# A change to a kernel

A Trainium2 kernel in Tile. Each change is traced through the code before it is run; then its result is given, and at the end why.

## The inputs

From the reference program:

~~~python
D_MODEL = 1024
BATCH = 1
SEQ = 4096
DEPTH = 1
MEM_LEN = 256
EPS = 1e-6
LRU_WIDTH = D_MODEL
LRU_HEADS = 8
LRU_HEAD_DIM = LRU_WIDTH // LRU_HEADS
CONV_WIDTH = 4
LRU_C = 8.0
GLA_HEADS = 4
GLA_DV = D_MODEL // 8
GLA_DK = GLA_DV // 2
GLA_V_WIDTH = GLA_HEADS * GLA_DV
GLA_K_WIDTH = GLA_HEADS * GLA_DK
GLA_RANK = 16
GLA_TAU = 16.0
GLA_CHUNK = 64
XA_HEADS = 4
XA_HEAD_DIM = D_MODEL // 8
XA_WIDTH = XA_HEADS * XA_HEAD_DIM
MIX_WIDTH = LRU_WIDTH + GLA_V_WIDTH + XA_WIDTH
IN_SIZES = (LRU_WIDTH, GLA_K_WIDTH, GLA_K_WIDTH, GLA_V_WIDTH, GLA_RANK, XA_WIDTH, MIX_WIDTH)
IN_WIDTH = LRU_WIDTH + 2 * GLA_K_WIDTH + GLA_V_WIDTH + GLA_RANK + XA_WIDTH + MIX_WIDTH
kernel_name = "hybrid_rglru_gla_memxattn_parallel_heads"
_first_inputs = setup_inputs
_narrow_inputs = setup_inputs
~~~

The reference program's inputs, by name, type and shape:

~~~text
x: float32 [1, 4096, 1024]
mem: float32 [1, 256, 1024]
norm_g: float32 [1, 1024]
mem_norm_g: float32 [1, 1024]
w_in: float32 [1, 1024, 4624]
conv_w: float32 [1, 4, 1024]
conv_b: float32 [1, 1024]
lru_w_a: float32 [1, 8, 128, 128]
lru_b_a: float32 [1, 8, 128]
lru_w_i: float32 [1, 8, 128, 128]
lru_b_i: float32 [1, 8, 128]
lru_lambda: float32 [1, 1024]
gla_w_g2: float32 [1, 16, 256]
gla_b_g: float32 [1, 256]
gla_norm_g: float32 [1, 512]
w_mem_kv: float32 [1, 1024, 1024]
w_out: float32 [1, 2048, 1024]
final_norm_g: float32 [1024]
~~~

## The kernel

This version passes the check below.

~~~python
import math
from contextlib import ExitStack
import concourse.bass as bass
import concourse.tile as tile
from concourse import bass_utils, mybir
from concourse.masks import make_identity, make_upper_triangular
from concourse._compat import with_exitstack
F32 = mybir.dt.float32
F32R = mybir.dt.float32r
BF16 = mybir.dt.bfloat16
U32 = mybir.dt.uint32
AF = mybir.ActivationFunctionType
ALU = mybir.AluOpType
AX = mybir.AxisListType
PSUM = bass.MemoryType.PSUM
DRAM = bass.MemoryType.DRAM
P = 128
D = 1024
KT = 8
UNIT = 512
NU = 2
BLK = UNIT * NU
NSUB = BLK // P
EPS = 1e-6
LW = 1152
C_CW, C_CB, C_BA, C_BI, C_LAM, C_BG, C_GN, C_NG, C_MG = 0, 32, 40, 48, 56, 64, 66, 70, 78
NPRM = 86
VW = 272
@with_exitstack
def hybrid_layer(ctx: ExitStack, tc: tile.TileContext, x, x_t, mem, mem_t, final_g,
                 w_lru, w_v0, w_oth, w_g2, w_mem, w_out, prm, out):
    nc = tc.nc
    T = x.shape[0]
    nblk = T // BLK
    ntb = T // P
    dram = ctx.enter_context(tc.tile_pool(name="dram", bufs=1, space=DRAM))
    y_ds = [dram.tile([NSUB, P, 16, P], F32, name=f"y_d{b}", tag=f"y_d{b}") for b in range(nblk)]
    ps = ctx.enter_context(tc.tile_pool(name="ps", bufs=4, space=PSUM))
    cst = ctx.enter_context(tc.tile_pool(name="cst", bufs=1))
    small = ctx.enter_context(tc.tile_pool(name="small", bufs=4))
    def acc(name):
        return ps.tile([P, 512], F32, tag="acc", name=name)
    def aux(name):
        return ps.tile([P, 512], F32, tag="aux", name=name)
    ident = cst.tile([P, P], F32, name="ident")
    make_identity(nc, ident)
    mhalf = cst.tile([P, 4], F32, name="mhalf")
    nc.gpsimd.memset(mhalf, -0.5)
    prm_sb = cst.tile([P, NPRM], F32, name="prm_sb")
    def col(c, n=1):
        return prm_sb[:, c:c + n]
    def rstd_of(ss, n, cols, tag, eng=None):
        ms = small.tile([P, cols], F32, tag=tag + "m", name=tag + "m")
        (eng or nc.gpsimd).tensor_scalar(out=ms, in0=ss, scalar1=1.0 / n, scalar2=EPS, op0=ALU.mult, op1=ALU.add)
        r = small.tile([P, cols], F32, tag=tag + "r", name=tag + "r")
        nc.gpsimd.tensor_tensor(out=r, in0=ms, in1=mhalf[:, :cols], op=ALU.pow)
        return r
    def mm3(o, w_hi, w_lo, r_hi, r_lo, start, stop):
        nc.tensor.matmul(o, w_hi, r_hi, start=start, stop=False)
        nc.tensor.matmul(o, w_hi, r_lo, start=False, stop=False)
        nc.tensor.matmul(o, w_lo, r_hi, start=False, stop=stop)
    hp = ctx.enter_context(tc.tile_pool(name="hp", bufs=2))
    p1 = ExitStack()
    c1 = p1.enter_context(tc.tile_pool(name="c1", bufs=1))
    xp = p1.enter_context(tc.tile_pool(name="xp", bufs=1))
    wp = p1.enter_context(tc.tile_pool(name="wp", bufs=2))
    wk = p1.enter_context(tc.tile_pool(name="wk", bufs=2))
    wk1 = p1.enter_context(tc.tile_pool(name="wk1", bufs=1))
    active = []
    def tick():
        for g in list(active):
            if next(g, None) is None:
                active.remove(g)
    def spawn(g):
        active.append(g)
    def big(tag, dt=F32):
        return wk.tile([P, BLK], dt, tag=tag, name=tag)
    def one(tag, dt=F32, w=512):
        return wk1.tile([P, w], dt, tag=tag, name=tag)
    def load_group(srcs, width):
        hi = wp.tile([P, 2, LW], F32R, tag="whi", name="whi")
        lo = wp.tile([P, 2, LW], F32R, tag="wlo", name="wlo")
        for i, s in enumerate(srcs):
            raw = wp.tile([P, LW], F32, tag="raw", name="raw")
            nc.sync.dma_start(out=raw[:, :width], in_=s)
            nc.scalar.copy(out=hi[:, i, :width], in_=raw[:, :width])
            nc.vector.tensor_tensor(out=lo[:, i, :width], in0=raw[:, :width],
                                    in1=hi.bitcast(F32)[:, i, :width], op=ALU.subtract)
        return hi, lo
    def proj(o, wg, i, h, n=UNIT):
        hi, lo = wg
        hh, hl = h
        for kt in range(KT):
            s = slice(kt * P, (kt + 1) * P)
            mm3(o, hi[:, i, s], lo[:, i, s], hh[:, kt, :n], hl[:, kt, :n], kt == 0, kt == KT - 1)
    def prep_gen(src, src_t, tok0, n, c_g, hsel, spare=None, lean=False):
        w = n * P
        nk = D // w
        t = slice(tok0 * P, tok0 * P + w)
        pend = []
        def load(i):
            xt = big(spare[i % len(spare)]) if lean else xp.tile([P, D], F32, tag="xt", name="xt", bufs=2)
            xt = xt.rearrange("p (k t) -> p k t", t=w)
            nc.sync.dma_start(out=xt, in_=src_t[i * nk * P:(i + 1) * nk * P, t].rearrange("(k p) t -> p k t", p=P))
            pend.append(xt)
        if lean:
            for i in range(KT // nk):
                load(i)
            sq = xp.tile([P, D], F32, tag="x", name="sqs")[:, :w]
            for i in range(KT // nk):
                for k in range(nk):
                    if i + k == 0:
                        nc.scalar.activation(out=sq, in_=pend[i][:, k], func=AF.Square)
                        continue
                    s2 = wk.tile([P, w], F32, tag="t2", name="s2")
                    nc.scalar.activation(out=s2, in_=pend[i][:, k], func=AF.Square)
                    nc.vector.tensor_tensor(out=sq, in0=sq, in1=s2, op=ALU.add)
            ss = aux("ss")[:, :n]
            for c in range(n):
                nc.tensor.matmul(ss[:, c:c + 1], sq[:, c * P:(c + 1) * P], ones[:, 0:1], start=True, stop=True)
        else:
            ss = small.tile([P, n], F32, tag="xss", name="xss", bufs=3)
            for c in range(n):
                xr = big(spare[c % len(spare)]) if spare else xp.tile([P, D], F32, tag="x", name="x")
                nc.sync.dma_start(out=xr, in_=src[(tok0 + c) * P:(tok0 + c + 1) * P, :])
                junk = wk.tile([P, D], BF16, tag="t2", name="junk")
                nc.scalar.activation(out=junk, in_=xr, func=AF.Square, accum_out=ss[:, c:c + 1])
        r = rstd_of(ss, D, n, "x", nc.vector if lean else nc.gpsimd)
        yield 1
        if not lean:
            for i in range(2):
                load(i)
        yield 1
        pr = aux("rb")
        for c in range(n):
            nc.tensor.transpose(out=pr[:, c * P:(c + 1) * P], in_=r[:, c:c + 1].broadcast_to([P, P]),
                                identity=ident)
        rb = xp.tile([P, w], F32, tag="rb", name="rb")
        nc.scalar.copy(out=rb, in_=pr[:, :w])
        hh = hp.tile([P, KT, UNIT], F32R, tag="hh", name="hh")
        hl = hp.tile([P, KT, UNIT], F32R, tag="hl", name="hl")
        hsel((hh, hl))
        for i in range(KT // nk):
            xt = pend.pop(0)
            for k in range(nk):
                kt = i * nk + k
                nc.vector.scalar_tensor_tensor(out=xt[:, k], in0=xt[:, k], scalar=col(c_g + kt), in1=rb,
                                               op0=ALU.mult, op1=ALU.mult)
                nc.scalar.copy(out=hh[:, kt, :w], in_=xt[:, k])
                nc.vector.tensor_tensor(out=hl[:, kt, :w], in0=xt[:, k], in1=hh.bitcast(F32)[:, kt, :w],
                                        op=ALU.subtract)
            if not lean and i + 2 < KT // nk:
                load(i + 2)
            yield 1
    hsel = {}
    def prep_x(b, u):
        kw = {}
        if b == 0:
            kw = dict(spare=("r", "a") if u == 0 else ("sg", "i"))
        return prep_gen(x, x_t, (b * NU + u) * 4, 4, C_NG, lambda h: hsel.__setitem__((b, u), h), **kw)
    ones = c1.tile([P, P], F32, name="ones")
    nc.gpsimd.memset(ones, 1.0)
    mem_prep = prep_gen(mem, mem_t, 0, 2, C_MG, lambda h: hsel.__setitem__("m", h), ("sg", "i"))
    next(mem_prep)
    nc.sync.dma_start(out=prm_sb, in_=prm)
    wm = [load_group([w_mem[0], w_mem[1]], 1024)]
    next(mem_prep)
    for _ in mem_prep:
        pass
    hm = hsel["m"]
    wm.append(load_group([w_mem[2], w_mem[3]], 1024))
    pending = [prep_x(0, 0), prep_x(0, 1)]
    cmask = c1.tile([P, P], F32, name="cmask")
    make_upper_triangular(nc, cmask)
    attm = []
    for i in range(4):
        t = c1.tile([P, 2, P], F32, name=f"attm{i}")
        nc.gpsimd.memset(t, 0.0)
        attm.append(t)
    qzt = []
    for i in range(2):
        t = c1.tile([P, 4, 2, P], F32, name=f"qz{i}")
        nc.gpsimd.memset(t, 0.0)
        qzt.append(t)
    halo = cst.tile([P, 8, 3], F32, name="halo")
    nc.gpsimd.memset(halo, 0.0)
    hst = cst.tile([P, 8], F32, name="hst")
    nc.gpsimd.memset(hst, 0.0)
    s_st = []
    for p in range(2):
        t = c1.tile([P, P], F32, name=f"s_st{p}")
        nc.gpsimd.memset(t, 0.0)
        s_st.append(t)
    lam = col(C_LAM, 8)
    sc = cst.tile([P, 8, 8], F32, name="sc")
    e_ = sc[:, 0, :]
    nc.scalar.activation(out=e_, in_=lam, func=AF.Abs)
    nc.scalar.activation(out=e_, in_=e_, func=AF.Exp, scale=-1.0)
    d_ = sc[:, 1, :]
    nc.gpsimd.tensor_scalar(out=d_, in0=e_, scalar1=2.0, scalar2=None, op0=ALU.add)
    nc.vector.reciprocal(out=d_, in_=d_)
    s_ = sc[:, 2, :]
    nc.gpsimd.tensor_tensor(out=s_, in0=e_, in1=d_, op=ALU.mult)
    s2_ = sc[:, 3, :]
    nc.gpsimd.tensor_tensor(out=s2_, in0=s_, in1=s_, op=ALU.mult)
    q_ = sc[:, 4, :]
    nc.gpsimd.tensor_scalar(out=q_, in0=s2_, scalar1=1.0 / 19, scalar2=1.0 / 17, op0=ALU.mult, op1=ALU.add)
    for n in (15, 13, 11, 9, 7, 5, 3, 1):
        nc.gpsimd.tensor_tensor(out=q_, in0=q_, in1=s2_, op=ALU.mult)
        nc.gpsimd.tensor_scalar(out=q_, in0=q_, scalar1=1.0 / n, scalar2=None, op0=ALU.add)
    nc.gpsimd.tensor_tensor(out=q_, in0=q_, in1=s_, op=ALU.mult)
    m_ = sc[:, 5, :]
    nc.gpsimd.tensor_scalar(out=m_, in0=lam, scalar1=-1.0, scalar2=0.0, op0=ALU.mult, op1=ALU.max)
    c4 = cst.tile([P, 8], F32, name="c4")
    nc.gpsimd.tensor_scalar(out=q_, in0=q_, scalar1=2.0, scalar2=None, op0=ALU.mult)
    nc.gpsimd.tensor_tensor(out=c4, in0=q_, in1=m_, op=ALU.add)
    nc.gpsimd.tensor_scalar(out=c4, in0=c4, scalar1=4.0, scalar2=None, op0=ALU.mult)
    c4n = cst.tile([P, 8], F32, name="c4n")
    nc.gpsimd.tensor_scalar(out=c4n, in0=c4, scalar1=-1.0, scalar2=None, op0=ALU.mult)
    nba = cst.tile([P, 8], F32, name="nba")
    nc.gpsimd.tensor_scalar(out=nba, in0=col(C_BA, 8), scalar1=-1.0, scalar2=None, op0=ALU.mult)
    hbi = cst.tile([P, 8], F32, name="hbi")
    nc.gpsimd.tensor_scalar(out=hbi, in0=col(C_BI, 8), scalar1=0.5, scalar2=None, op0=ALU.mult)
    hgn = cst.tile([P, 4], F32, name="hgn")
    nc.gpsimd.tensor_scalar(out=hgn, in0=col(C_GN, 4), scalar1=0.5, scalar2=None, op0=ALU.mult)
    nbg = c1.tile([P, 2], F32, name="nbg")
    nc.gpsimd.tensor_scalar(out=nbg, in0=col(C_BG, 2), scalar1=-1.0, scalar2=None, op0=ALU.mult)
    gt = c1.tile([P, 4, 96], F32, name="gt")
    nc.gpsimd.memset(gt, 0.0)
    w2raw = wk1.tile([96, 256], F32, tag="ulo", name="w2raw")
    nc.sync.dma_start(out=w2raw, in_=w_g2)
    w2 = c1.tile([96, 256], F32R, name="w2")
    nc.scalar.copy(out=w2, in_=w2raw)
    nc.vector.tensor_tensor(out=w2[32:64, :], in0=w2raw[32:64, :], in1=w2.bitcast(F32)[32:64, :], op=ALU.subtract)
    km_hi = c1.tile([P, 4, 256], F32R, name="km_hi")
    km_lo = c1.tile([P, 4, 256], F32R, name="km_lo")
    vm_hi = c1.tile([P, 2, 512], F32R, name="vm_hi")
    vm_lo = c1.tile([P, 2, 512], F32R, name="vm_lo")
    def usl(u):
        return slice(u * UNIT, (u + 1) * UNIT)
    def silu_gate(wg, i, h, sg, u):
        g = acc("gate")
        proj(g, wg, i, h)
        def post():
            nc.scalar.activation(out=sg[:, usl(u)], in_=g, func=AF.Tanh, scale=0.5)
            nc.vector.scalar_tensor_tensor(out=sg[:, usl(u)], in0=sg[:, usl(u)], scalar=1.0, in1=g,
                                           op0=ALU.add, op1=ALU.mult)
            yield 1
        spawn(post())
    def store_y(b, ct, y):
        nc.sync.dma_start(out=y_ds[b][:, :, ct, :].rearrange("s p t -> p s t"),
                          in_=y.rearrange("p (s t) -> p s t", t=P))
    class Group:
        def __init__(self, b, j, wg):
            self.b, self.j, self.wg = b, j, wg
            self.setup()
        def setup(self):
            pass
    class Lru(Group):
        def setup(self):
            self.sg = self.rr = None
            self.eager = self.b == nblk - 1 and self.j >= 6
        def unit(self, u, h):
            wg = self.wg
            o = acc("u")
            proj(o, wg, 0, h)
            spawn(self.post(u, o))
            yield 1
            if self.sg is None:
                self.sg = big("sg")
            silu_gate(wg, 1, h, self.sg, u)
            yield 1
        def post(self, u, o):
            b, j, (hi, lo) = self.b, self.j, self.wg
            uc = wk.tile([P, UNIT], F32, tag="uc", name="uc")
            nc.scalar.activation(out=uc, in_=o, func=AF.Identity, scale=col(C_CW + 24 + j), bias=col(C_CB + j))
            for d in range(1, 4):
                w = col(C_CW + (3 - d) * 8 + j)
                nc.vector.scalar_tensor_tensor(out=uc[:, d:UNIT], in0=o[:, 0:UNIT - d], scalar=w,
                                               in1=uc[:, d:UNIT], op0=ALU.mult, op1=ALU.add)
                nc.vector.scalar_tensor_tensor(out=uc[:, 0:d], in0=halo[:, j, 3 - d:3], scalar=w,
                                               in1=uc[:, 0:d], op0=ALU.mult, op1=ALU.add)
            nc.vector.tensor_copy(out=halo[:, j, :], in_=o[:, UNIT - 3:UNIT])
            uhi, ulo = one("uhi", F32R), one("ulo", F32R)
            nc.scalar.copy(out=uhi, in_=uc)
            nc.vector.tensor_tensor(out=ulo, in0=uc, in1=uhi.bitcast(F32), op=ALU.subtract)
            yield 1
            yield 1
            if self.rr is None:
                self.rr, self.ii, self.aa = big("r"), big("i"), big("a")
            rr, ii, aa, sg = self.rr, self.ii, self.aa, self.sg
            pr, pi = aux("pr"), aux("pi")
            mm3(pr, hi[:, 0, 1024:1152], lo[:, 0, 1024:1152], uhi, ulo, True, True)
            mm3(pi, hi[:, 1, 1024:1152], lo[:, 1, 1024:1152], uhi, ulo, True, True)
            nc.scalar.activation(out=rr[:, usl(u)], in_=pr, func=AF.Abs, bias=col(C_BA + j))
            nc.scalar.activation(out=aa[:, usl(u)], in_=pr, func=AF.Relu, scale=-1.0, bias=nba[:, j:j + 1])
            nc.scalar.activation(out=ii[:, usl(u)], in_=pi, func=AF.Tanh, scale=0.5, bias=hbi[:, j:j + 1])
            nc.vector.scalar_tensor_tensor(out=ii[:, usl(u)], in0=ii[:, usl(u)], scalar=1.0, in1=uc,
                                           op0=ALU.add, op1=ALU.mult)
            if u < NU - 1 and not self.eager:
                return
            yield 1
            yield 1
            w = usl(u) if self.eager else slice(0, BLK)
            nc.scalar.activation(out=rr[:, w], in_=rr[:, w], func=AF.Tanh, scale=0.5)
            nc.scalar.activation(out=aa[:, w], in_=aa[:, w], func=AF.Exp, scale=-1.0)
            nc.vector.scalar_tensor_tensor(out=rr[:, w], in0=rr[:, w], scalar=1.0, in1=aa[:, w],
                                           op0=ALU.add, op1=ALU.mult)
            nc.scalar.activation(out=aa[:, w], in_=rr[:, w], func=AF.Exp, scale=c4n[:, j:j + 1])
            nc.scalar.activation(out=rr[:, w], in_=rr[:, w], func=AF.Tanh, scale=c4[:, j:j + 1])
            for v in range(NU):
                if self.eager and v != u:
                    continue
                a2 = wk.tile([P, UNIT], F32, tag="t2", name="a2")
                nc.scalar.activation(out=a2, in_=aa[:, usl(v)], func=AF.Square)
                nc.vector.scalar_tensor_tensor(out=rr[:, usl(v)], in0=a2, scalar=1.0, in1=rr[:, usl(v)],
                                               op0=ALU.add, op1=ALU.mult)
            nc.scalar.activation(out=rr[:, w], in_=rr[:, w], func=AF.Sqrt, scale=0.0625)
            nc.vector.tensor_tensor(out=ii[:, w], in0=ii[:, w], in1=rr[:, w], op=ALU.mult)
            nc.vector.tensor_tensor_scan(out=ii[:, w], data0=aa[:, w], data1=ii[:, w], initial=hst[:, j:j + 1],
                                         op0=ALU.mult, op1=ALU.add)
            nc.vector.tensor_copy(out=hst[:, j:j + 1], in_=ii[:, w.stop - 1:w.stop])
            nc.vector.tensor_tensor(out=ii[:, w], in0=ii[:, w], in1=sg[:, w], op=ALU.mult)
            if u == NU - 1:
                store_y(b, j, ii)
            yield 1
    class Xa(Group):
        def setup(self):
            self.sg = None
        def unit(self, u, h):
            wg = self.wg
            o = acc("q")
            proj(o, wg, 0, h)
            spawn(self.post(u, o))
            yield 1
            if self.sg is None:
                self.sg = big("sg")
            silu_gate(wg, 1, h, self.sg, u)
            yield 1
        def post(self, u, o):
            j = self.j
            SC = P ** -0.5
            qhi, qlo = one("uhi", F32R), one("ulo", F32R)
            nc.scalar.copy(out=qhi, in_=o)
            nc.vector.tensor_tensor(out=qlo, in0=o, in1=qhi.bitcast(F32), op=ALU.subtract)
            yield 1
            pts = []
            for c2 in range(2):
                sp = aux("sp").rearrange("p (c m) -> p c m", c=2)
                for c in range(2):
                    t = slice((2 * c2 + c) * P, (2 * c2 + c + 1) * P)
                    nc.tensor.matmul(sp[:, c, :], qhi[:, t], km_hi[:, j, :], start=True, stop=False)
                    nc.tensor.matmul(sp[:, c, :], qhi[:, t], km_lo[:, j, :], start=False, stop=False)
                    nc.tensor.matmul(sp[:, c, :], qlo[:, t], km_hi[:, j, :], start=False, stop=True)
                nm = small.tile([P, 2], F32, tag="nm", name="nm")
                nc.vector.tensor_reduce(out=nm, in_=sp, op=ALU.max, axis=AX.X)
                nc.vector.tensor_scalar(out=nm, in0=nm, scalar1=-SC, scalar2=None, op0=ALU.mult)
                pe = wk.tile([P, 2, 256], F32, tag="t2", name="pe")
                sm = small.tile([P, 2], F32, tag="sm", name="sm")
                for c in range(2):
                    nc.scalar.activation(out=pe[:, c, :], in_=sp[:, c, :], func=AF.Exp, scale=SC,
                                         bias=nm[:, c:c + 1], accum_out=sm[:, c:c + 1])
                nc.vector.reciprocal(out=sm, in_=sm)
                for c in range(2):
                    nc.vector.tensor_scalar(out=pe[:, c, :], in0=pe[:, c, :], scalar1=sm[:, c:c + 1],
                                            scalar2=0.5, op0=ALU.mult, op1=ALU.mult)
                pts.append(pe)
            yield 1
            yield 1
            phi = wk.tile([P, 2, UNIT], F32R, tag="r", name="phi")
            plo = wk.tile([P, 2, UNIT], F32R, tag="a", name="plo")
            for m in range(2):
                pt = aux("pT")
                for c in range(4):
                    nc.tensor.transpose(out=pt[:, c * P:(c + 1) * P],
                                        in_=pts[c // 2][:, c % 2, m * P:(m + 1) * P], identity=ident)
                nc.scalar.copy(out=phi[:, m, :], in_=pt)
                nc.vector.tensor_tensor(out=plo[:, m, :], in0=pt, in1=phi.bitcast(F32)[:, m, :], op=ALU.subtract)
            yield 1
            ov = aux("ov")
            d = slice(j * P, (j + 1) * P)
            for m in range(2):
                mm3(ov, vm_hi[:, m, d], vm_lo[:, m, d], phi[:, m, :], plo[:, m, :], m == 0, m == 1)
            sg = self.sg
            nc.vector.tensor_tensor(out=sg[:, usl(u)], in0=ov, in1=sg[:, usl(u)], op=ALU.mult)
            if u == NU - 1:
                store_y(self.b, 12 + j, sg)
            yield 1
    gla = [{}, {}]
    gla_lr = {}
    class GlaV(Group):
        def setup(self):
            gla[self.j].clear()
            gla[self.j]["v"] = [None, None]
            if self.j == 0:
                gla_lr["gr"] = xp.tile([96, BLK], F32R, tag="glr", name="glr")
        def unit(self, u, h):
            hi, lo = self.wg
            lr = self.j == 0
            w = VW if lr else 256
            vt = wk.tile([P, 4, 256], F32, tag="ra"[u], name="v")
            gla[self.j]["v"][u] = vt
            for c2 in range(2):
                for c in (2 * c2, 2 * c2 + 1):
                    o = acc("vp")[:, :w]
                    t = slice(c * P, (c + 1) * P)
                    for kt in range(KT):
                        s = slice((kt % 4) * w, (kt % 4 + 1) * w)
                        wh, wl = hi[:, kt // 4, s], lo[:, kt // 4, s]
                        hh, hl = h[0][:, kt, t], h[1][:, kt, t]
                        nc.tensor.matmul(o, hh, wh, start=kt == 0, stop=False)
                        nc.tensor.matmul(o, hh, wl, start=False, stop=False)
                        nc.tensor.matmul(o, hl, wh, start=False, stop=kt == KT - 1)
                    nc.scalar.copy(out=vt[:, c, :], in_=o[:, 0:256])
                    if lr:
                        nc.vector.tensor_copy(out=gt[:, c, :].rearrange("p (r n) -> p r n", r=3)[:, :, 0:16],
                                              in_=o[:, 256:VW].unsqueeze(1).broadcast_to([P, 3, 16]))
                if lr and c2 == 1:
                    spawn(self.low_rank(u))
                yield 1
        def low_rank(self, u):
            yield 1
            gr = gla_lr["gr"]
            o = aux("gp")
            for c in range(4):
                nc.tensor.transpose(out=o[0:96, c * P:(c + 1) * P], in_=gt[:, c, :], identity=ident)
            nc.scalar.copy(out=gr[:, usl(u)], in_=o[0:96, :])
            nc.vector.tensor_tensor(out=gr[64:96, usl(u)], in0=o[64:96, :],
                                    in1=gr.bitcast(F32)[64:96, usl(u)], op=ALU.subtract)
            yield 1
            if u == NU - 1:
                gla[0]["dec"] = gla_decay(0)
                yield 1
    class GlaG(Group):
        def setup(self):
            gla[self.j]["sg"] = [None, None]
        def unit(self, u, h):
            sgs = gla[self.j]["sg"]
            for hd in range(2):
                if sgs[hd] is None:
                    sgs[hd] = big("sg")
                silu_gate(self.wg, hd, h, sgs[hd], u)
                yield 1
    def gla_decay(p):
        gr = gla_lr["gr"]
        az, rl = big("r"), big("a")
        for u in range(NU):
            z = aux("z")
            nc.tensor.matmul(z, w2[:, p * P:(p + 1) * P], gr[:, usl(u)], start=True, stop=True)
            nc.scalar.activation(out=az[:, usl(u)], in_=z, func=AF.Abs, bias=col(C_BG + p))
            nc.scalar.activation(out=rl[:, usl(u)], in_=z, func=AF.Relu, scale=-1.0, bias=nbg[:, p:p + 1])
        nc.scalar.activation(out=az, in_=az, func=AF.Exp, scale=-1.0)
        nc.scalar.activation(out=az, in_=az, func=AF.Ln, bias=1.0)
        nc.vector.tensor_tensor(out=rl, in0=rl, in1=az, op=ALU.add)
        for s in range(NSUB):
            t = slice(s * P, (s + 1) * P)
            nc.vector.tensor_tensor_scan(out=az[:, t], data0=ones, data1=rl[:, t], initial=0.0,
                                         op0=ALU.mult, op1=ALU.add)
        v3 = lambda t: t.rearrange("p (s t) -> p s t", t=P)
        mid = v3(az)[:, :, 63:64]
        em = small.tile([P, NSUB], F32, tag="em", name="em", bufs=2)
        nc.scalar.activation(out=em.unsqueeze(2), in_=mid, func=AF.Exp, scale=-1.0 / 16)
        nc.vector.tensor_tensor(out=v3(rl), in0=v3(az), in1=mid.broadcast_to([P, NSUB, P]), op=ALU.subtract)
        nc.scalar.activation(out=az, in_=rl, func=AF.Exp, scale=-1.0 / 16)
        nc.scalar.activation(out=rl, in_=rl, func=AF.Exp, scale=1.0 / 16)
        fs = small.tile([P, NSUB], F32, tag="fs", name="fs", bufs=2)
        e2 = v3(az)[:, :, 127:128]
        nc.vector.tensor_tensor(out=fs[:, 0:NSUB - 1].unsqueeze(2), in0=e2[:, 0:NSUB - 1, :],
                                in1=em[:, 1:NSUB].unsqueeze(2), op=ALU.mult)
        nc.vector.tensor_copy(out=fs[:, NSUB - 1:NSUB], in_=e2[:, NSUB - 1, :])
        st = s_st[p]
        nc.vector.tensor_scalar(out=st, in0=st, scalar1=em[:, 0:1], scalar2=None, op0=ALU.mult)
        return az, rl, fs
    class GlaQ(Group):
        def unit(self, u, h):
            g = gla[self.j]
            if "dec" not in g:
                g["dec"] = gla_decay(self.j)
            ep, em_, fs = g["dec"]
            qz = qzt[u]
            o = acc("q")
            proj(o, self.wg, 0, h)
            o3 = o.rearrange("p (s t) -> p s t", t=P)
            ep3 = ep[:, usl(u)].rearrange("p (s t) -> p s t", t=P)
            for hd in range(2):
                r = slice(hd * 64, hd * 64 + 64)
                nc.vector.scalar_tensor_tensor(out=qz[r, :, hd, :], in0=o3[r], scalar=0.125, in1=ep3[r],
                                               op0=ALU.mult, op1=ALU.mult)
            yield 1
            o = acc("k")
            proj(o, self.wg, 1, h)
            spawn(self.post(u, o))
            yield 1
        def post(self, u, o):
            p = self.j
            g = gla[p]
            ep, em_, fs = g["dec"]
            vt, sgs, qz = g["v"][u], g["sg"], qzt[u]
            kd = wk.tile([P, UNIT], F32, tag="uc", name="kd")
            nc.vector.tensor_tensor(out=kd, in0=o, in1=em_[:, usl(u)], op=ALU.mult)
            yield 1
            yield 1
            def att(c2):
                pa = aux("pa").rearrange("p (c a t) -> p c a t", c=2, a=2)
                for c in range(2):
                    s = 2 * c2 + c
                    nc.tensor.matmul(pa[:, c], kd[:, s * P:(s + 1) * P], qz[:, s], start=True, stop=True)
                for c in range(2):
                    nc.vector.copy_predicated(attm[2 * c2 + c],
                                              cmask.bitcast(U32).unsqueeze(1).broadcast_to([P, 2, P]), pa[:, c])
            pk = aux("pk")
            for s in range(4):
                nc.tensor.transpose(out=pk[:, s * P:(s + 1) * P], in_=kd[:, s * P:(s + 1) * P], identity=ident)
            kt_ = wk.tile([P, UNIT], F32, tag="t2", name="ktk")
            nc.scalar.copy(out=kt_, in_=pk)
            att(0)
            yield 1
            att(1)
            pkv = aux("pkv").rearrange("p (s d) -> p s d", d=P)
            for s in range(4):
                for hd in range(2):
                    r = slice(hd * 64, hd * 64 + 64)
                    nc.tensor.matmul(pkv[r, s, :], kt_[:, s * P + hd * 64:s * P + hd * 64 + 64],
                                     vt[:, s, hd * P:(hd + 1) * P], start=True, stop=True)
            sts = [s_st[p]] + [small.tile([P, P], F32, tag="st", name="st", bufs=3) for _ in range(3)]
            def advance(s, dst):
                sub = u * 4 + s
                nc.vector.tensor_tensor(out=dst, in0=sts[s], in1=pkv[:, s, :], op=ALU.add)
                nc.vector.tensor_scalar(out=dst, in0=dst, scalar1=fs[:, sub:sub + 1], scalar2=None, op0=ALU.mult)
            for s in range(3):
                advance(s, sts[s + 1])
            yield 1
            on = big("i").rearrange("p (a d) -> p a d", d=P)
            for c2 in range(2):
                po = aux("po").rearrange("p (a d) -> p a d", d=P)
                for c in range(2):
                    s = 2 * c2 + c
                    for hd in range(2):
                        nc.tensor.matmul(po[:, 2 * c + hd, :], qz[:, s, hd, :], sts[s], start=True, stop=False)
                        nc.tensor.matmul(po[:, 2 * c + hd, :], attm[s][:, hd, :], vt[:, s, hd * P:(hd + 1) * P],
                                         start=False, stop=True)
                if c2 == 0:
                    advance(3, s_st[p])
                sq = wk.tile([P, 4, P], F32, tag="t2", name="sq")
                nc.scalar.activation(out=sq, in_=po, func=AF.Square)
                ss = small.tile([P, 4], F32, tag="oss", name="oss")
                nc.vector.tensor_reduce(out=ss, in_=sq, op=ALU.add, axis=AX.X)
                r = rstd_of(ss, P, 4, "o")
                nc.vector.tensor_tensor(out=on[:, 4 * c2:4 * c2 + 4, :], in0=po, in1=r.unsqueeze(2).broadcast_to([P, 4, P]), op=ALU.mult)
            yield 1
            for hd in range(2):
                pt = aux("pt")
                for s in range(4):
                    nc.tensor.transpose(out=pt[:, s * P:(s + 1) * P], in_=on[:, 2 * s + hd, :],
                                        identity=ident)
                sg = sgs[hd]
                nc.vector.tensor_tensor(out=sg[:, usl(u)], in0=pt, in1=sg[:, usl(u)], op=ALU.mult)
                if u == NU - 1:
                    store_y(self.b, 8 + 2 * p + hd, sg)
            yield 1
    kinds = {"L": Lru, "X": Xa, "V": GlaV, "G": GlaG, "Q": GlaQ}
    def srcs(k, n):
        if k == "L":
            return [w_lru[n, 0], w_lru[n, 1]], LW
        if k == "V" and n == 0:
            return [w_v0[0], w_v0[1]], 4 * VW
        i = 6 + n if k == "X" else 3 * n + "VGQ".index(k)
        return [w_oth[i, 0], w_oth[i, 1]], 1024
    def parse(t):
        return [[(g[0], int(g[1])) for g in e.split("+")] for e in t.split()]
    orders = [parse("V0+G0 Q0 L0 L1 X0 L2 L3 X1 L4 V1 G1 Q1 L5 X2 L6 X3+L7")] * (nblk - 1)
    orders.append(parse("V0+G0 Q0 L0 L1 X0 L2 L3 X1 L4 V1 G1 Q1 X2 L5 X3 L6+L7"))
    flat = [(b, k, n) for b in range(nblk) for e in orders[b] for k, n in e]
    loaded = {}
    def load_next(i):
        if i < len(flat) and i not in loaded:
            loaded[i] = load_group(*srcs(*flat[i][1:]))
    def mem_post(ct, o):
        if ct < 4:
            nc.scalar.copy(out=km_hi[:, ct, :], in_=o[:, :256])
            nc.vector.tensor_tensor(out=km_lo[:, ct, :], in0=o[:, :256],
                                    in1=km_hi.bitcast(F32)[:, ct, :], op=ALU.subtract)
            return
        j = ct - 4
        vt = one("uhi")
        nc.scalar.copy(out=vt[:, :256], in_=o[:, :256])
        yield 1
        pv = aux("pv").rearrange("p (m d) -> p m d", d=P)
        for m in range(2):
            nc.tensor.transpose(out=pv[:, m, :], in_=vt[:, m * P:(m + 1) * P], identity=ident)
        dst = (slice(None), slice(0, 2), slice(j * P, (j + 1) * P))
        nc.scalar.copy(out=vm_hi[dst], in_=pv[:, 0:2, :])
        nc.vector.tensor_tensor(out=vm_lo[dst], in0=pv[:, 0:2, :], in1=vm_hi.bitcast(F32)[dst],
                                op=ALU.subtract)
        yield 1
    for g in range(4):
        if 0 < g < 3:
            wm.append(load_group([w_mem[2 * g + 2], w_mem[2 * g + 3]], 1024))
            if g == 1:
                next(pending[0])
                next(pending[0])
                spawn(pending[0])
        elif g == 3:
            load_next(0)
            next(pending[1])
        for i in range(2):
            o = acc("mkv")
            proj(o[:, :256], wm[g], i, hm, n=256)
            spawn(mem_post(2 * g + i, o))
            tick()
    load_next(1)
    wo = {}
    def wo_split(ct, raw, hi, lo):
        if 8 <= ct < 12:
            gn = hgn[:, ct - 8:ct - 7]
            nc.scalar.activation(out=hi, in_=raw, func=AF.Copy, scale=gn)
            nc.vector.scalar_tensor_tensor(out=lo, in0=raw, scalar=gn, in1=hi.bitcast(F32),
                                           op0=ALU.mult, op1=ALU.subtract)
        else:
            nc.scalar.copy(out=hi, in_=raw)
            nc.vector.tensor_tensor(out=lo, in0=raw, in1=hi.bitcast(F32), op=ALU.subtract)
        wo[ct] = (hi, lo)
    def wo_gen(cts):
        hi = hp.tile([P, 4, D], F32R, tag="hh", name="wohi")
        lo = hp.tile([P, 4, D], F32R, tag="hl", name="wolo")
        for i, ct in enumerate(cts):
            raw = wp.tile([P, LW], F32, tag="raw", name="raw")
            nc.sync.dma_start(out=raw[:, :D], in_=w_out[ct * P:(ct + 1) * P, :])
            wo_split(ct, raw[:, :D], hi[:, i, :], lo[:, i, :])
            yield 1
    pos = 0
    for b in range(nblk):
        for ei, e in enumerate(orders[b]):
            last = ei == len(orders[b]) - 1
            if ei == 0:
                while pending[0] in active:
                    tick()
                next(pending[1])
                spawn(pending[1])
            load_next(pos)
            load_next(pos + 1)
            gs = [kinds[k](b, n, loaded.pop(pos + i)) for i, (k, n) in enumerate(e)]
            if last and b + 1 < nblk:
                pending = [prep_x(b + 1, 0), prep_x(b + 1, 1)]
                for g in pending + pending[:1]:
                    next(g)
            for u in range(NU):
                for gi, g in enumerate(gs):
                    if len(gs) > 1 and u == 1 and gi == 1:
                        load_next(pos + 2)
                    for _ in g.unit(u, hsel[b, u]):
                        tick()
                if last and u == 0:
                    spawn(pending[0] if b + 1 < nblk else wo_gen(range(0, 4)))
            pos += len(gs)
    while active:
        tick()
    p1.close()
    yp = ctx.enter_context(tc.tile_pool(name="yp", bufs=2))
    rp = ctx.enter_context(tc.tile_pool(name="rp", bufs=2))
    w2a = ctx.enter_context(tc.tile_pool(name="w2a", bufs=1))
    w2b = ctx.enter_context(tc.tile_pool(name="w2b", bufs=1))
    fg_b = w2a.tile([P, D], F32, name="fg_b")
    def load_y(tb):
        yr = yp.tile([P, 16, P], F32, tag="yr", name="yr", bufs=1)
        nc.sync.dma_start(out=yr, in_=y_ds[tb // NSUB][tb % NSUB])
        yh = yp.tile([P, 16, P], F32R, tag="yh", name="yh")
        yl = yp.tile([P, 16, P], F32R, tag="yl", name="yl")
        nc.scalar.copy(out=yh, in_=yr)
        nc.vector.tensor_tensor(out=yl, in0=yr, in1=yh.bitcast(F32), op=ALU.subtract)
        xt = rp.tile([P, D], F32, tag="xr", name="xr")
        nc.sync.dma_start(out=xt, in_=x[tb * P:(tb + 1) * P, :])
        return yh, yl, xt, [acc("out"), acc("out")]
    def out_mm(y, ct, n):
        yh, yl, _, o = y
        c = slice(n * 512, (n + 1) * 512)
        hi, lo = wo[ct]
        mm3(o[n], yh[:, ct, :], yl[:, ct, :], hi[:, c], lo[:, c], ct == 0, ct == 15)
    def finish(tb, y):
        _, _, xt, o = y
        ss = small.tile([P, 2], F32, tag="fss", name="fss", bufs=2)
        for n in range(2):
            c = slice(n * 512, (n + 1) * 512)
            nc.vector.tensor_tensor(out=xt[:, c], in0=xt[:, c], in1=o[n], op=ALU.add)
            junk = rp.tile([P, 512], BF16, tag="j2", name="j2")
            nc.scalar.activation(out=junk, in_=xt[:, c], func=AF.Square, accum_out=ss[:, n:n + 1])
        nc.vector.tensor_tensor(out=ss[:, 0:1], in0=ss[:, 0:1], in1=ss[:, 1:2], op=ALU.add)
        r = rstd_of(ss[:, 0:1], D, 1, "f")
        if tb < ntb - 1:
            nc.vector.scalar_tensor_tensor(out=xt, in0=xt, scalar=r, in1=fg_b, op0=ALU.mult, op1=ALU.mult)
            nc.sync.dma_start(out=out[tb * P:(tb + 1) * P, :], in_=xt)
        else:
            for n in range(2):
                c = slice(n * 512, (n + 1) * 512)
                nc.vector.scalar_tensor_tensor(out=xt[:, c], in0=xt[:, c], scalar=r, in1=fg_b[:, c],
                                               op0=ALU.mult, op1=ALU.mult)
                nc.sync.dma_start(out=out[tb * P:(tb + 1) * P, c], in_=xt[:, c])
    ys = [load_y(0), load_y(1)]
    for ct in range(16):
        if ct >= 4:
            raw = rp.tile([P, D], F32, tag="wraw", name="wraw", bufs=3)
            nc.sync.dma_start(out=raw, in_=w_out[ct * P:(ct + 1) * P, :])
            if ct == 4:
                hi4 = hp.tile([P, 4, D], F32R, tag="hh", name="wohi")
                lo4 = hp.tile([P, 4, D], F32R, tag="hl", name="wolo")
            if ct < 8:
                hi, lo = hi4[:, ct - 4, :], lo4[:, ct - 4, :]
            else:
                wpool = w2a if ct < 10 else w2b
                hi = wpool.tile([P, D], F32R, name=f"wohi{ct}")
                lo = wpool.tile([P, D], F32R, name=f"wolo{ct}")
            wo_split(ct, raw, hi, lo)
        for y in ys if ct < 12 else ys[:1]:
            for n in range(2):
                out_mm(y, ct, n)
    nc.sync.dma_start(out=fg_b, in_=final_g.partition_broadcast(P))
    for ct in range(12, 16):
        for n in range(2):
            out_mm(ys[1], ct, n)
    for tb in range(2):
        finish(tb, ys[tb])
    for tb in range(2, ntb):
        y = load_y(tb)
        for n in range(2):
            for ct in range(16):
                out_mm(y, ct, n)
        finish(tb, y)
def _pack(inputs):
    import numpy as np
    a = {k: np.asarray(v) for k, v in inputs.items()}
    w = a["w_in"][0]
    o_u, o_q, o_k, o_v, o_lr, o_xa, o_g = 0, 1024, 1280, 1536, 2048, 2064, 2576
    def ct(mat, c, n=128):
        return mat[:, c:c + n].reshape(8, 128, n).transpose(1, 0, 2).reshape(128, 8 * n)
    wa, wi = a["lru_w_a"][0], a["lru_w_i"][0]
    w_lru = np.stack([np.stack([
        np.concatenate([ct(w, o_u + 128 * j), wa[j]], 1),
        np.concatenate([ct(w, o_g + 128 * j), wi[j]], 1)]) for j in range(8)])
    oth = []
    lr = ct(w, o_lr, 16).reshape(128, 8, 16)
    v0 = np.concatenate([ct(w, o_v, 256).reshape(128, 8, 256), lr], 2).reshape(128, 2, -1).transpose(1, 0, 2)
    for p in range(2):
        v = ct(w, o_v + 256 * p, 256)
        oth.append([v[:, :1024], v[:, 1024:]])
        oth.append([ct(w, o_g + 1024 + 256 * p), ct(w, o_g + 1024 + 256 * p + 128)])
        oth.append([ct(w, o_q + 128 * p), ct(w, o_k + 128 * p)])
    for j in range(4):
        oth.append([ct(w, o_xa + 128 * j), ct(w, o_g + 1536 + 128 * j)])
    w_oth = np.stack([np.stack(o) for o in oth])
    w_mem = np.stack([ct(a["w_mem_kv"][0], 128 * c) for c in range(8)])
    w_g2 = np.tile(a["gla_w_g2"][0], (6, 1))
    def chan(v):
        return v.reshape(-1, 128).T
    prm = np.concatenate(
        [chan(a["conv_w"][0][t]) for t in range(4)]
        + [chan(a["conv_b"][0]), chan(a["lru_b_a"][0].reshape(-1)), chan(a["lru_b_i"][0].reshape(-1)),
           chan(a["lru_lambda"][0]), chan(a["gla_b_g"][0]), chan(a["gla_norm_g"][0]),
           chan(a["norm_g"][0]), chan(a["mem_norm_g"][0])], axis=1)
    return {
        "x": a["x"][0], "x_t": a["x"][0].T, "mem": a["mem"][0], "mem_t": a["mem"][0].T,
        "final_g": a["final_norm_g"], "w_lru": w_lru, "w_v0": v0, "w_oth": w_oth, "w_g2": w_g2,
        "w_mem": w_mem, "w_out": a["w_out"][0], "prm": prm,
    }
def kernel(**inputs):
    import numpy as np
    import concourse.bacc as bacc
    from concourse.bass_utils import run_bass_kernel_spmd
    nc = bacc.Bacc("TRN2", target_bir_lowering=False, num_devices=1)
    arrays, args = {}, []
    for name, v in _pack(inputs).items():
        v = np.ascontiguousarray(v)
        arrays[f"in_{name}"] = v
        args.append(nc.dram_tensor(f"in_{name}", v.shape, mybir.dt.from_np(v.dtype), kind="ExternalInput").ap())
    seq = arrays["in_x"].shape[0]
    args.append(nc.dram_tensor("out_0", (seq, D), F32, kind="ExternalOutput").ap())
    with tile.TileContext(nc) as tc:
        hybrid_layer(tc, *args)
    r = run_bass_kernel_spmd(nc, [arrays], core_ids=[0])
    return r.results[0]["out_0"].reshape(1, seq, D)
~~~

## The check

Each version is built for the chip and then run in the instruction-level simulator with its race detector on. The run must end, and the outputs must be finite and agree with the reference within bounds. A version can fail by a data race, a semaphore race, a deadlock, NaN or inf, wrong values, a read of memory that it has not written, or a refusal by the build. The simulator fills memory that was never written with NaN and refuses most reads of bytes that still belong to an earlier tile. Tile gives a tile its slot at its first write; tiles of one tag take their slots in the order in which the code first writes them, while other ready work may be reordered; a deadlock over slots is found when the kernel is built.

## Change 1, to the kernel above

~~~diff
--- before.py
+++ after.py
@@ -223,7 +223,7 @@
     nc.gpsimd.tensor_scalar(out=hbi, in0=col(C_BI, 8), scalar1=0.5, scalar2=None, op0=ALU.mult)
     hgn = cst.tile([P, 4], F32, name="hgn")
     nc.gpsimd.tensor_scalar(out=hgn, in0=col(C_GN, 4), scalar1=0.5, scalar2=None, op0=ALU.mult)
-    nbg = c1.tile([P, 2], F32, name="nbg")
+    nbg = c1.tile([P, 16], F32, name="nbg")[:, 0:2]
     nc.gpsimd.tensor_scalar(out=nbg, in0=col(C_BG, 2), scalar1=-1.0, scalar2=None, op0=ALU.mult)
     gt = c1.tile([P, 4, 96], F32, name="gt")
     nc.gpsimd.memset(gt, 0.0)
~~~

### Trace

1. The diff has one hunk. `nbg` changes from a `[P, 2]` F32 tile in pool `c1` (bufs=1, SBUF) to columns 0:2 of a `[P, 16]` F32 tile under the same name. The row grows from 8 bytes to 64 bytes per partition. No PSUM bank, loop, DMA, explicit semaphore or other tag is touched.

2. Who writes the bytes? `nc.gpsimd.tensor_scalar(out=nbg, in0=col(C_BG, 2), scalar1=-1.0, ...)` has an output of shape [128, 2] at step 1 and an input of columns 64:66 of `prm_sb`, also [128, 2]. The shapes match. The output starts at the tile's own base, so a 4-byte element is aligned, and GpSimd works in SBUF only here. That write is legal.

3. Who reads them? Only `gla_decay`, through `bias=nbg[:, p:p + 1]`. For p = 0 this is column 0 of the slice, and for p = 1 it is column 1. The second slice is taken on a view that starts at column 0, so both land where the Pool instruction wrote. The operand is `[128, 1]` fp32, a valid per-partition bias for ScalarE, and dim 0 now steps a 16-element row, which is exactly one row of the new tensor.

4. Are columns 2 to 15 ever read? They are never written, so a read of them would fail the check. The full tile has no name of its own after the slice, and `nbg` can reach only two columns. `gla_decay` runs with p in {0, 1}, from `gla_decay(0)` in `low_rank` and `gla_decay(self.j)` in `GlaQ`. No read reaches the remainder.

5. Does the view lose the tile's tracking or lifetime? The same form stands in `o = acc("vp")[:, :w]`, where the slice alone carries matmul writes and later reads. In `c1` the tag `nbg` has one slot and one tile, so nothing competes for it. The read-after-write from Pool to Activation lies on the two accessed columns, and Tile generates that wait.

6. Does it still fit? The kernel is tight, so bytes per partition are added with each slot rounded to 32.
 - `cst`: 512 + 32 + 352 + 96 + 32 + 256 + five of 32 = 1440.
 - `small`: `xm`, `xr`, `nm`, `sm`, `oss`, `om`, `or`, `fm`, `fr` at 128 each = 1152; `xss` 96; `em`, `fs`, `fss` 192; `st` 1536; sum 2976.
 - `hp`: 2 x (16384 + 16384) = 65536.
 - `c1` before: `ones` and `cmask` 1024, `attm` 4096, `qz` 8192, `s_st` 1024, `nbg` 32, `gt` 1536, `w2` 1024, `km` 8192, `vm` 8192 = 33312.
 - `xp`: 8192 + 4096 + 2048 + 4096 = 18432.
 - `wp`: 18432 + 18432 + 9216 = 46080.
 - `wk`: `sg`, `r`, `i`, `a` at 8192 each, `t2` and `uc` at 4096 each = 40960.
 - `wk1`: 4096.
 The total before is 212832.

7. The Trainium skill's SBUF page gives 224 KiB active less 16 KiB of descriptor scratch, about 208 KiB, or 212992 bytes. Before the change 160 bytes remain. `nbg` now takes 64 instead of 32, so the total is 212864 and 128 remain. Could coarser rounding spoil this? At 64-byte rounding, the seven 32-byte slots of `cst` alone would add 224 bytes and the passing kernel would already be over, so 32 or finer holds. Without rounding, growth is 56 bytes against a smaller base. Fixed constants that the builder might place in SBUF are not printed, and their size stays unknown; the visible sum fits.

8. Do shifted addresses matter? `gt`, `w2`, `km_hi` and later tiles may move by a multiple of 32 bytes. That keeps 4-byte alignment and changes no start partition, so quadrants stay as before. After `p1.close()`, `c1` is gone. The second phase holds 1440 + 2976 + 65536 plus `yp` 40960, `rp` 22528, `w2a` 20480 and `w2b` 49152 = 203072, untouched by the hunk.

9. Weighing: the values, shapes and dependencies of `nbg` are unchanged. The riskiest new access is the bias read `nbg[:, p:p + 1]`, closed by the two-column write `out=nbg`. The only real exposure is a build refusal for space, and the sum leaves 128 bytes. The forecast is that the version will pass.

Verdict before the run: it passes the check (chance of passing: 87 in 100).

### Result

The version was refused by the build.

~~~text
ValueError: Not enough space for pool "wk1" with 4 kb per partition, max_allocated=0 in MemoryType.SB. There was 3.96875 kb per partition left
  Pool allocated at kernel.py:68
  line 777, in kernel: hybrid_layer(tc, *args)
~~~

## Trying a fix

The message says pool `wk1` needs 4 kb per partition, its tags `uhi` and `ulo` at 2048 bytes each, and 3.96875 kb, or 4064 bytes, were left: 32 short. By the trace's sums the seven pools opened before `wk1` hold 208736 bytes before the change and 208768 after it, so the room in this build is 208768 + 4064 = 212832, not 212992. The passing kernel filled it exactly, and `nbg` at `[P, 16]` adds 32. The missing 160 bytes are likely the unprinted fixed data that step 7 left open. This repair frees one 32-byte slot without shrinking `nbg`. `sc` is `[P, 8, 8]` and only rows 0 to 5 are used, so `c4n`, 8 columns wide, can take row 7; this changes no buffer count.

~~~diff
--- before.py
+++ after.py
@@ -216,5 +216,5 @@
     nc.gpsimd.tensor_tensor(out=c4, in0=q_, in1=m_, op=ALU.add)
     nc.gpsimd.tensor_scalar(out=c4, in0=c4, scalar1=4.0, scalar2=None, op0=ALU.mult)
-    c4n = cst.tile([P, 8], F32, name="c4n")
+    c4n = sc[:, 7, :]
     nc.gpsimd.tensor_scalar(out=c4n, in0=c4, scalar1=-1.0, scalar2=None, op0=ALU.mult)
     nba = cst.tile([P, 8], F32, name="nba")
~~~

The pool `cst` drops from 1440 to 1408 bytes, the total returns to 212832, and `wk1` finds exactly its 4096 bytes. Row 7 of `sc` has no other writer or reader, keeps shape `[P, 8]`, and is written before `c4n[:, j:j + 1]` reads it. `sc` now lives longer, but its tag has one tile only. The remaining risk is an exact fit with no byte spare, as the passing kernel had. Chance of passing: 95 in 100.

The patched version passed the check.

The run confirms that one freed 32-byte slot is enough for the build and that `c4n` works in row 7 of `sc`; the patched version was not run on a chip. What holds the 160 bytes stays a guess at lines not printed. The patch cures the fault, adds no order between the engines' instructions that the old tile lacked, and keeps `nbg` at `[P, 16]`. It gives up a spare row of `sc` and leaves no byte over; `c4` could have taken row 6 instead.

## Why change 1 failed

The rule that decides the case is the allocator's: a tile is charged for its whole declared row, padded to 32 bytes, and a slice such as `[:, 0:2]` gives nothing back. Before the change `nbg` was padded to one unit, which just fitted. `wk1` is the last pool opened in the first phase, so it is the one refused, although `c1` grew.

On a chip. The build refuses this version, so no program exists and nothing reaches a chip.

The trace in hindsight. Step 7 went wrong: "or 212992 bytes. Before the change 160 bytes remain." Step 6's itemised total of 212832 recounts correctly, as does the growth from 32 to 64. The error was the room assumed for them. The Trainium skill's SBUF page says about 208 KiB is usable; step 7 took that as exact to the byte, with nothing else in it.

Either something outside the listed tiles takes 160 bytes or the ceiling is that much lower; neither the message nor the passing run says which. Step 7 raised builder constants as an unknown and then closed with "the visible sum fits", and step 9 leaned on the 128 bytes left. The trace's own sum showed before the run that the kernel sat within 160 bytes of an approximate limit and that the change spent another 32-byte unit on columns nobody reads. That margin could not support a confident pass. Steps 2 to 5, on values and dependencies, and step 8's second-phase total of 203072 stand.

To carry over. When a change widens even a tiny SBUF tile in a nearly full kernel, count the whole allocation in 32-byte units, not the slice kept from it. Treat a computed slack of a few hundred bytes against an approximate ceiling as possibly none.
